# A change to a kernel

A Trainium2 kernel in raw Bass. Each change is traced through the code before it is run; then its result is given, and at the end why.

## The inputs

From the reference program:

~~~python
D_MODEL = 1024
BATCH = 1
SEQ = 1024
DEPTH = 2
N_EVEN = (DEPTH + 1) // 2
N_ODD = DEPTH // 2
N_DIR = 2
EPS = 1e-6
CONV_W = 4
SSD_WIDTH = D_MODEL
SSD_HEADDIM = 64
SSD_HEADS = SSD_WIDTH // SSD_HEADDIM
SSD_GROUPS = 4
SSD_HPG = SSD_HEADS // SSD_GROUPS
SSD_STATE = 128
SSD_XBC = SSD_WIDTH + 2 * SSD_GROUPS * SSD_STATE
SSD_CHUNK = 64
LRU_WIDTH = D_MODEL
LRU_BLOCKS = 16
LRU_BLOCK = LRU_WIDTH // LRU_BLOCKS
LRU_C = 8.0
CONV_CH = SSD_XBC + LRU_WIDTH
EVEN_IN = CONV_CH + SSD_WIDTH + LRU_WIDTH + N_DIR * SSD_HEADS
EVEN_MIX = SSD_WIDTH + LRU_WIDTH
HGRN_WIDTH = D_MODEL
HGRN_HEADDIM = 128
HGRN_HEADS = HGRN_WIDTH // HGRN_HEADDIM
HGRN_CHUNK = 32
HGRN_SCALE = HGRN_HEADDIM ** -0.5
ODD_IN = 5 * HGRN_WIDTH
D_FF = 4 * D_MODEL
kernel_name = 'hybrid_ssd_rglru_hgrn2_encoder'
~~~

The reference program's inputs, by name, type and shape:

~~~text
x: float32 [1, 1024, 1024]
even_w_in: float32 [1, 1024, 5152]
even_conv_w: float32 [1, 4, 3072]
even_conv_b: float32 [1, 3072]
ssd_a_log: float32 [1, 2, 16]
ssd_dt_bias: float32 [1, 2, 16]
ssd_d: float32 [1, 16]
ssd_norm_w: float32 [1, 1024]
lru_w_a: float32 [1, 2, 16, 64, 64]
lru_b_a: float32 [1, 2, 1024]
lru_w_x: float32 [1, 2, 16, 64, 64]
lru_b_x: float32 [1, 2, 1024]
lru_lambda: float32 [1, 2, 1024]
even_w_out: float32 [1, 2048, 1024]
odd_w_in: float32 [1, 1024, 5120]
hgrn_lb_logits: float32 [2, 1024]
hgrn_norm_w: float32 [1, 1024]
odd_w_out: float32 [1, 1024, 1024]
norm_mix: float32 [2, 1024]
norm_mlp: float32 [2, 1024]
mlp_w1: float32 [2, 1024, 4096]
mlp_w2: float32 [2, 4096, 1024]
norm_final: float32 [1024]
~~~

## The kernel

This version passes the check below. Parts that the changes do not touch are left out, as marked.

~~~python
import numpy as np
from contextlib import ExitStack, contextmanager
import concourse.bass as bass
from concourse import mybir
F32 = mybir.dt.float32
U32 = mybir.dt.uint32
F32R = mybir.dt.float32r
ACT = mybir.ActivationFunctionType
ALU = mybir.AluOpType
P = 128
S = 1024
D = 1024
KT = D // P
# ... lines 14 to 29 left out
class Gemm:
# ... lines 31 to 42 left out
    def load_pair(self, sp, i, wait=True):
        for s in range(2):
            if wait:
                sp.wait_ge(self.w_ready[s], i)
            sp.dma_start(self.raw[s][:], self.w[2 * i + s]).then_inc(self.raw_full[s], 16)
    def load(self, sp, first, end):
        with sp.Fori(first + 1, min(end + 1, self.pairs)) as i:
            self.load_pair(sp, i)
    def split_pair(self, pool, i, wait=True):
        for s in range(2):
# ... lines 53 to 57 left out
            pool.tensor_tensor(hi, self.raw[s][:], self.zero[:, 0:1].to_broadcast([P, KT * P]), ALU.add)\
# ... lines 59 to 61 left out
    def split(self, pool, first, end):
        with pool.Fori(first + 1, min(end + 1, self.pairs)) as i:
# ... lines 64 to 79 left out
def setup_phase(nc, io, c, g, x, x_full):
    with phase(nc, "su") as (ctx, sb, sem):
# ... lines 82 to 93 left out
        def _(sp):
            g.load_pair(sp, 0, wait=False)
            for dst, src in loads:
                sp.dma_start(dst, src).then_inc(loaded, 16)
            for k in range(KT):
                sp.dma_start(x[:, k, :], io["xT"][:, k, :]).then_inc(x_full[k], 16)
# ... lines 100 to 115 left out
        def _(dve):
# ... lines 117 to 129 left out
            dve.tensor_scalar(c["oml"][:], c["lb_e"][:], 0.25, 0.25, ALU.mult, ALU.add)
            dve.tensor_scalar(c["noml"][:], c["lb_e"][:], -0.25, -0.25, ALU.mult, ALU.add)
            dve.tensor_scalar(c["lnb"][:], c["lb_e"][:], -0.25, 0.75, ALU.mult, ALU.add)
            dve.tensor_scalar(c["hg_gain"][:], c["hgrn_norm"][:], 0.5, None, ALU.mult)
class Softplus:
# ... lines 135 to 140 left out
    def dve(self, dve, a_done, v_done, a_count, n):
# ... lines 142 to 148 left out
        step(dve.tensor_scalar(s, e, 2.0, None, ALU.add))
# ... lines 150 to 153 left out
        for d in (15, 13, 11, 9, 7, 5, 3):
            step(dve.scalar_tensor_tensor(out=e, in0=e, scalar=1.0 / d, in1=q, op0=ALU.add, op1=ALU.mult))
        step(dve.scalar_tensor_tensor(out=e, in0=e, scalar=1.0, in1=s, op0=ALU.add, op1=ALU.mult))
        step(dve.tensor_scalar(s, self.z, self.sign, 0.0, ALU.mult, ALU.max))
        step(dve.scalar_tensor_tensor(out=self.out, in0=e, scalar=2.0, in1=s, op0=ALU.mult, op1=ALU.add))
# ... lines 159 to 161 left out
def lru_phase(nc, io, c, g, hi, lo, psum):
    with phase(nc, "lr") as (ctx, sb, sem):
# ... lines 164 to 183 left out
        def _(sp):
            def rest(i, b, s, pair):
                if not (isinstance(i, int) and i == KT - 1):
                    g.load_pair(sp, pair)
                else:
                    g.load_pair(sp, KT)
# ... lines 190 to 250 left out
        def _(dve):
# ... lines 252 to 256 left out
            def conv(i, b, s, pair):
                dve.wait_ge(tap0, i + 1)
                for k in range(1, 4):
                    if k > 1:
                        dve.wait_ge(taps, i * 3 + (k - 1))
                    dve.scalar_tensor_tensor(out=u[b][:], in0=up[:, k:k + S], scalar=c["conv_w"][:, bass.ds(i, 1), k],
                                             in1=u[b][:], op0=ALU.mult, op1=ALU.add).then_inc(taps, 1)
            def rest(i, b, s, pair):
                for d in range(2):
                    dve.wait_ge(decay, i * 6 + (3 * d + 3))
                    dve.scalar_tensor_tensor(out=th[d][:], in0=a2[d][:], scalar=1.0, in1=th[d][:],
                                             op0=ALU.add, op1=ALU.mult).then_inc(q_done, 1)
                    dve.scalar_tensor_tensor(out=tx[d][:], in0=tx[d][:], scalar=1.0, in1=u[b][:],
                                             op0=ALU.add, op1=ALU.mult).then_inc(step, 1)
                for d in range(2):
# ... lines 272 to 277 left out
                    dve.tensor_tensor_scan(h[d][:, t], a[d][:, t], tx[d][:, t], 0.0, ALU.mult, ALU.add)\
                       .then_inc(step, 1)
                dve.wait_ge(step, i * 7 + 6)
                dve.tensor_tensor(h[0][:], h[0][:], h[1][:], ALU.add).then_inc(step, 1)
# ... lines 282 to 286 left out
def conv_phase(nc, io, c, g, hi, lo, psum, dt_t):
    with phase(nc, "cv") as (ctx, sb, sem):
# ... lines 289 to 293 left out
        XZ, BC, BASE = PAIRS_XZ, PAIRS_BC, PAIRS_LRU
# ... lines 295 to 298 left out
        def _(sp):
            with sp.Fori(0, XZ) as n:
                g.load_pair(sp, n + (BASE + 1))
# ... lines 302 to 312 left out
            with sp.Fori(0, BC - 1) as i:
                g.load_pair(sp, i + (BASE + XZ + 1))
                store_bc(i)
            g.load_pair(sp, BASE + XZ + BC)
            store_bc(BC - 1)
            g.load_pair(sp, BASE + XZ + BC + 1)
# ... lines 319 to 349 left out
        def conv_taps(dve, s, m, idx):
            dve.wait_ge(tap0[s], m + 1)
            for k in range(1, 4):
                if k > 1:
                    dve.wait_ge(taps[s], m * 3 + k)
                dve.scalar_tensor_tensor(out=acc[s][:], in0=up[s][:, k:k + S],
                                         scalar=c["conv_w"][:, bass.ds(idx, 1), k], in1=acc[s][:],
                                         op0=ALU.mult, op1=ALU.add).then_inc(taps[s], 1)
# ... lines 358 to 446 left out
def ssd_back_states_phase(nc, io, co, hb, psum):
    with phase(nc, "bs") as (ctx, sb, sem):
# ... lines 449 to 458 left out
        def _(sp):
            def load(cc, q):
                sp.dma_start(bt[q][:], io["bt_d"][cc]).then_inc(full[q], 16)
                sp.dma_start(xs[q][:], io["xs_d"][cc]).then_inc(full[q], 16)
            for j in range(LAST):
                if j >= 4:
                    sp.wait_ge(s_done, j - 3)
                load(LAST - j, j % 4)
# ... lines 467 to 489 left out
        def _(dve):
            dve.memset(hb[:, LAST, :], 0.0).then_inc(h_done, 2)
            def step(j, q, i):
# ... lines 493 to 501 left out
                dve.tensor_tensor(half(new), psum[q][:], half(new), ALU.add).then_inc(h_done, 1)
            steps(dve, step)
def ssd_phase(nc, io, c, co, hb, u, psum):
    with phase(nc, "sd") as (ctx, sb, sem):
# ... lines 506 to 549 left out
        def _(sp):
            def load(i, m):
                h, c_ = m % 2, 2 * i + m // 2
                t = bass.ds(c_ * P, P)
                for dst, src in ((bc[m][:], io["b_d"][2 * h:2 * h + 2, :, t].rearrange("g p t -> p g t")),
                                 (cc_[m][:], io["c_d"][2 * h:2 * h + 2, :, t].rearrange("g p t -> p g t")),
                                 (xs[m][:], io["xs_d"][c_][:, h * CW:(h + 1) * CW]),
                                 (bt[m][:], io["bt_d"][c_][:, h * 256:(h + 1) * 256]),
                                 (z[m][:], io["z_d"][4 * h:4 * h + 4, :, t].rearrange("k p t -> p k t"))):
                    sp.dma_start(dst, src).then_inc(full[m], 16)
            for m in range(4):
                load(0, m)
            with sp.Fori(1, TURNS) as i:
                for m in range(4):
                    sp.wait_ge(u_ok[m % 2], 2 * i + m // 2)
                    load(i, m)
# ... lines 566 to 651 left out
        def _(dve):
# ... lines 653 to 680 left out
            def back_(i, m):
# ... lines 682 to 691 left out
                dve.tensor_tensor(y[h][:], y[h][:], y2[h][:], ALU.add).then_inc(dstep, 1)
                dve.wait_ge(dstep, n + 3)
                dve.tensor_tensor(hf[:, h, :], psum[3][:, 0, :], hf[:, h, :], ALU.add).then_inc(hf_ok[h], 1)
                dve.wait_ge(dstep, n + 4)
                dve.tensor_tensor(y[h][:], psum[1][:, 1, :], y[h][:], ALU.add).then_inc(dstep, 1)
                dve.wait_ge(dx_ok[h], c_ + 1)
                dve.wait_ge(dstep, n + 5)
                dve.tensor_tensor(y[h][:], y[h][:], dx[h][:], ALU.add).then_inc(y_ok[h], 1)
# ... lines 700 to 724 left out
def rsqrt_steps(dve, done, n, v, r, t, src, inv_n):
# ... lines 726 to 730 left out
    step(dve.tensor_scalar(v, src, inv_n, EPS, ALU.mult, ALU.add))
    step(dve.tensor_scalar(t.bitcast(I32), v.bitcast(I32), 1, None, ALU.arith_shift_right))
    step(dve.tensor_scalar(r.bitcast(I32), t.bitcast(I32), -1.0, MAGIC, ALU.mult, ALU.add))
    for _ in range(4):
        step(dve.tensor_tensor(t, r, r, ALU.mult))
        step(dve.scalar_tensor_tensor(out=t, in0=t, scalar=-0.5, in1=v, op0=ALU.mult, op1=ALU.mult))
        step(dve.scalar_tensor_tensor(out=r, in0=t, scalar=1.5, in1=r, op0=ALU.add, op1=ALU.mult))
# ... lines 738 to 762 left out
def norm_phase(nc, c, src, groups, gain, hi, lo, psum, tag, load=None):
    per = KT // groups
    with phase(nc, tag) as (ctx, sb, sem):
# ... lines 766 to 780 left out
        def _(act):
            for k in range(KT):
# ... lines 783 to 787 left out
                if load is not None:
                    act.wait_ge(load[k], 16)
# ... lines 790 to 814 left out
        def _(dve):
# ... lines 816 to 818 left out
            for k in range(KT):
                if k % per > 0:
# ... lines 821 to 823 left out
                    dve.tensor_tensor(h[k % 4][:], h[(k - 1) % 4][:], h[k % 4][:], ALU.add).then_inc(added, 1)
# ... lines 825 to 842 left out
def gla_phase(nc, io, c, g, first, hi, lo, acc, rstd, psum):
    with phase(nc, "gl") as (ctx, sb, sem):
# ... lines 845 to 874 left out
        def slot(i, b, j):
            return (5 * b + j) % 2, 5 * i + (first + (5 * b + j) // 2)
# ... lines 877 to 883 left out
        def _(sp):
            for dst, n in ((scan0, "scan0"), (masks[0], "m_f"), (masks[1], "m_b")):
                sp.dma_start(dst[:], io[n]).then_inc(const_full, 16)
            def turn(n, i, b, cur, prev, prev2):
                if cur:
                    for p_ in ((1, 2, 3) if b == 0 else (4, 5)):
                        g.load_pair(sp, 5 * i + (first + p_))
# ... lines 891 to 904 left out
        def _(pool):
            g.split(pool, first, first + 5 * TURNS)
# ... lines 907 to 1067 left out
        def _(dve):
# ... lines 1069 to 1077 left out
            def turn(n, i, b, cur, prev, prev2):
# ... lines 1079 to 1125 left out
                if cur:
                    hd = bass.ds(n, 1)
                    for d in range(2):
                        dve.wait_ge(lg, 2 * n + d + 1)
                        dve.tensor_scalar(kk[d][:], kk[d][:], c["noml"][:, hd], c["oml"][:, hd], ALU.mult, ALU.add)\
                           .then_inc(kdone, 1)
                        t_ = slice(None) if d == 0 else slice(None, None, -1)
                        dve.tensor_tensor_scan(gs[d][:, t_], scan0[:], gs[d][:, t_], 0.0, ALU.mult, ALU.add)\
                           .then_inc(fsum, 1)
                    for d in range(2):
                        dve.wait_ge(fsum, 2 * n + d + 1)
                        if prev:
                            dve.wait_ge(wsum, n * 2)
                        dve.tensor_copy(tot[d][:], gs[d][:, 31 if d == 0 else 0::32]).then_inc(totd, 1)
                    for d in range(2):
                        dve.wait_ge(totd, 2 * n + d + 1)
                        a_ = d
                        xv = blocks(gs[d][:])[:, :, a_, :]
                        dve.tensor_tensor(xv, xv, tot[d][:, a_::2].unsqueeze(2).to_broadcast([P, NCH, 32]), ALU.subtract)\
                           .then_inc(xdone, 1)
                        if prev:
                            dve.wait_ge(wexp, n * 2)
                        dve.tensor_tensor(ws[d][:], tot[d][:, 1:2 * NCH - 2:2], tot[d][:, 2::2], ALU.add).then_inc(wsum, 1)
                    if prev:
                        dve.wait_ge(gated, n)
                    take(2, q[:], SCALE)
                if prev:
                    dve.wait_ge(wbc, n * 2 - 1)
                    dve.wait_ge(kv_ok, (n - 1) * 8 + 4)
                    fl = lambda ap: ap.rearrange("p v c -> p (v c)")
                    dve.tensor_tensor_scan(fl(m[0][:]), fl(wb[:]), fl(m[0][:]), 0.0, ALU.mult, ALU.add).then_inc(m_ok, 1)
                    kv_read(1, 1, Y, 3)
                    kv_read(1, 0, X, 4)
                    dve.wait_ge(wbc, n * 2)
                    dve.wait_ge(kv_ok, n * 8)
                    dve.tensor_tensor_scan(fl(m[1][:])[:, ::-1], fl(wb[:])[:, ::-1], fl(m[1][:])[:, ::-1], 0.0,
                                           ALU.mult, ALU.add).then_inc(m_ok, 1)
                if cur:
                    if prev:
                        dve.wait_ge(tr, n * 3)
                    take(3, v[:])
                    for d in range(2):
                        dve.wait_ge(en, 2 * n + d + 1)
                        dve.wait_ge(kdone, 2 * n + d + 1)
                        dve.tensor_tensor(kh[d][:], kh[d][:], kk[d][:], ALU.mult).then_inc(kh_ok, 1)
                    s, pair = slot(i, b, 2)
                    dve.wait_ge(g.psum_free[s], pair + 2)
                    for d in range(2):
                        dve.wait_ge(ep, 2 * n + d + 1)
                        dve.tensor_tensor(qh[d][:], qh[d][:], q[:], ALU.mult).then_inc(qh_ok, 1)
                    if prev2:
                        dve.wait_ge(o_ok, n - 1)
                    take(4, gate[b][:])
                    dve.wait_ge(gth, n + 1)
                    dve.scalar_tensor_tensor(out=gate[b][:], in0=q[:], scalar=1.0, in1=gate[b][:],
                                             op0=ALU.add, op1=ALU.mult).then_inc(gated, 1)
            turns(dve, turn)
def tail_phase(nc, io, c, g, x, acc, rstd, x_src, y_src, last, other, halves, first, gain, next_gain, store, psum, tag):
    with phase(nc, tag) as (ctx, sb, sem):
        t = [sb(f"t{s}", [P, S]) for s in range(2)]
        sq = sb("sq", [P, S])
        rms, rms_next = (RmsParts(c, lambda n, shape: sb(n + e, shape), lambda n: sem(n + e), sq[:], psum[2], psum[3])
                         for e in ("", "2"))
        y_full = [sem(f"y_full{s}") for s in range(2)]
        x_full = [sem(f"x_full{b}") for b in range(2)]
        (y_hi, y_ready, x_hi, x_ready, sq_done, acc_done, rstd_done, squared, hid_hi, hid_ready, stored) = (
            sem(n) for n in ("y_hi", "y_ready", "x_hi", "x_ready", "sq_done", "acc_done", "rstd_done",
                             "squared", "hid_hi", "hid_ready", "stored"))
        BL = FF // D
        PR = KT // 2
        BASE = first + halves * PR
        PAIRS = BASE + BL * 2 * PR
        (n_hi, n_lo), (h_hi, h_lo) = other, last
        block = ctx.enter_context(nc.Block())
        def stage_pairs(eng, body, start=0):
            with eng.Fori(start, PR) as i:
                for s in range(2):
                    body(i, s)
        @block.sync
        def _(sp):
            for k in range(KT):
                if k >= 2:
                    sp.wait_ge(y_ready, k - 1)
                sp.dma_start(t[k % 2][:], y_src[k]).then_inc(y_full[k % 2], 16)
                if k == 1:
                    g.load_pair(sp, first + 1)
            g.load(sp, first + 1, PAIRS)
            if next_gain is not None:
                for k in range(KT):
                    sp.wait_ge(g.psum_free[k % 2], PAIRS - PR + k // 2 + 2)
                    sp.dma_start(store[:, k, :], x[:, k, :]).then_inc(stored, 16)
                sp.wait_ge(stored, 16 * KT)
        @block.gpsimd
        def _(pool):
            g.split(pool, first, PAIRS)
        @block.tensor
        def _(pe):
            def out_pair(base, hi, lo, k_wait):
                g.tile(pe, base, 0, hi, lo, k_wait)
                g.tile(pe, base, 1, hi, lo)
                stage_pairs(pe, lambda i, s: g.tile(pe, i + base, s, hi, lo), 1)
            if halves == 2:
                out_pair(first, n_hi, n_lo, None)
            out_pair(BASE - PR, h_hi, h_lo, lambda k: pe.wait_ge(y_ready, k + 1))
            def spread(k):
                if k == PR:
                    rms.pe_spread(pe)
            def stage2(b, i, s):
                wait = (lambda k: pe.wait_ge(hid_ready, b * KT + (k + 1))) if s == 0 else None
                g.tile(pe, b * (2 * PR) + (i + (BASE + PR)), s, h_hi, h_lo, wait)
            g.tile(pe, BASE, 0, n_hi, n_lo, lambda k: pe.wait_ge(x_ready, k + 1))
            pe.wait_ge(acc_done, KT + 1)
            rms.pe_sums(pe, acc)
            g.tile(pe, BASE, 1, n_hi, n_lo, spread)
            stage_pairs(pe, lambda i, s: g.tile(pe, i + BASE, s, n_hi, n_lo), 1)
            stage_pairs(pe, lambda i, s: stage2(0, i, s))
            with pe.Fori(1, BL) as b:
                stage_pairs(pe, lambda i, s: g.tile(pe, b * (2 * PR) + (i + BASE), s, n_hi, n_lo))
                stage_pairs(pe, lambda i, s: stage2(b, i, s))
            pe.wait_ge(acc_done, 2 * KT + 2)
            if next_gain is None:
                rms_next.pe_sums(pe, acc)
                rms_next.pe_spread(pe)
        @block.scalar
        def _(act):
            def load_x(tiles):
                for q in tiles:
                    act.dma_start(x[:, q, :], x_src[:, q, :]).then_inc(x_full[q // 2 > 0], 16)
            if halves == 2:
                load_x(range(KT))
            for k in range(KT):
                act.wait_ge(y_full[k % 2], 16 * (k // 2 + 1))
                act.activation(h_hi[:, k, :], t[k % 2][:], ACT.Copy).then_inc(y_hi, 1)
                if halves == 1 and k >= KT // 2:
                    load_x(range(2 * k - KT, 2 * k - KT + 2))
            def norm_parts(i, s, pair, sums, gain):
                act.wait_ge(g.psum_free[s], i + (pair + 2))
                act.wait_ge(acc_done, 2 * i + (s + sums))
                if gain is not None:
                    act.activation(at(n_hi, 2 * i + s), at(x, 2 * i + s), ACT.Copy,
                                   scale=gain[:, bass.ds(2 * i + s, 1)]).then_inc(x_hi, 1)
                act.activation(sq[:], at(x, 2 * i + s), ACT.Square).then_inc(sq_done, 1)
            def hidden(b, i, s):
                n = b * KT + (2 * i + (s + 1))
                act.wait_ge(g.psum_free[s], b * (2 * PR) + (i + (BASE + 2)))
                act.activation(t[s][:], t[s][:], ACT.Square).then_inc(squared, 1)
                act.wait_ge(squared, n)
                act.activation(at(h_hi, 2 * i + s), t[s][:], ACT.Copy).then_inc(hid_hi, 1)
            stage_pairs(act, lambda i, s: norm_parts(i, s, BASE - PR, 1, gain))
            act.wait_ge(rms.spread_done, 1)
            act.activation(half(rstd[:]), psum[3][:], ACT.Copy).then_inc(rstd_done, 1)
            with act.Fori(0, BL) as b:
                stage_pairs(act, lambda i, s: hidden(b, i, s))
            stage_pairs(act, lambda i, s: norm_parts(i, s, PAIRS - PR, KT + 2, next_gain))
            if next_gain is None:
                act.wait_ge(rms_next.spread_done, 1)
                act.activation(half(rstd[:]), psum[3][:], ACT.Copy).then_inc(rstd_done, 1)
# ... lines 1283 to 1294 stand in the diff
                   .then_inc(g.psum_free[s], 1)
            def norm_parts(i, s, pair, parts, squares, sums, gain):
                add(i + pair, i, s)
                if gain is not None:
                    dve.wait_ge(x_hi, 2 * i + (s + 1 + parts))
                    dve.scalar_tensor_tensor(out=at(n_lo, 2 * i + s), in0=at(x, 2 * i + s),
                                             scalar=gain[:, bass.ds(2 * i + s, 1)],
                                             in1=at(n_hi, 2 * i + s).bitcast(F32),
                                             op0=ALU.mult, op1=ALU.subtract).then_inc(x_ready, 1)
                dve.wait_ge(sq_done, 2 * i + (s + 1 + squares))
                dve.wait_ge(acc_done, 2 * i + (s + sums))
                dve.tensor_tensor(acc[:], acc[:], sq[:], ALU.add).then_inc(acc_done, 1)
            def hidden(b, i, s):
                n = b * KT + (2 * i + (s + 1))
                dve.wait_ge(g.tile_done[s], b * (2 * PR) + (i + (BASE + 1)))
                dve.scalar_tensor_tensor(out=half(t[s][:]), in0=psum[s][:], scalar=0.0, in1=half(rstd[:]),
                                         op0=ALU.max, op1=ALU.mult).then_inc(g.psum_free[s], 1)
                dve.wait_ge(hid_hi, n)
                dve.tensor_tensor(at(h_lo, 2 * i + s), t[s][:], at(h_hi, 2 * i + s).bitcast(F32), ALU.subtract)\
                   .then_inc(hid_ready, 1)
# ... lines 1315 to 1329 stand in the diff
            dve.wait_ge(rstd_done, 1)
            def stage2(b, i, s):
                add(b * (2 * PR) + (i + (BASE + PR)), i, s)
            with dve.Fori(0, BL - 1) as b:
                stage_pairs(dve, lambda i, s: hidden(b, i, s))
                stage_pairs(dve, lambda i, s: stage2(b, i, s))
            stage_pairs(dve, lambda i, s: hidden(BL - 1, i, s))
            stage_pairs(dve, lambda i, s: norm_parts(i, s, PAIRS - PR, KT, KT, KT + 2, next_gain))
            dve.wait_ge(acc_done, 2 * KT + 2)
            if next_gain is None:
                rms_next.dve_roots(dve)
def final_phase(nc, x, rstd, gain, store, tag):
    with phase(nc, tag) as (ctx, sb, sem):
        done, stored = sem("done"), sem("stored")
        block = ctx.enter_context(nc.Block())
        @block.vector
        def _(dve):
            for k in range(KT):
                dve.scalar_tensor_tensor(out=x[:, k, :], in0=x[:, k, :], scalar=gain[:, k:k + 1], in1=rstd[:],
                                         op0=ALU.mult, op1=ALU.mult).then_inc(done, 1)
        @block.sync
        def _(sp):
            for k in range(KT):
                sp.wait_ge(done, k + 1)
                sp.dma_start(store[:, k, :], x[:, k, :]).then_inc(stored, 16)
            sp.wait_ge(stored, 16 * KT)
def at(t, k):
    return t[:, bass.ds(k, 1), :].rearrange("p k n -> p (k n)")
P_EVEN_OUT = PAIRS_IN
P_ODD_IN = P_EVEN_OUT + KT + FF // P
P_ODD_OUT = P_ODD_IN + 5 * GH // 2
CONST = dict(
    gains=[P, 5, KT], conv_w=[P, 24, 4], conv_b=[P, 24], gate_b=[P, KT, 4], dt_bias=[2 * HEADS, 1], ssd_norm=[P, KT],
    hgrn_norm=[P, KT], d_skip=[P, HEADS], ones=[P, P], ident=[P, P],
    a_exp=[P, 2 * HEADS], lb_e=[P, KT], lb_d=[P, KT], lru_rate=[P, 2, KT], lru_rate2=[P, 2, KT], lru_rate_n=[P, 2, KT],
    gate_bh=[P, KT, 4], oml=[P, KT], noml=[P, KT], lnb=[P, KT], hg_gain=[P, KT], zero=[P, 1])
TRIANGLES = ("m_ui", "m_us", "m_li", "m_ls")
SCRATCH = dict(yb_d=[KT, P, S], hg_d=[KT, P, S], z_d=[KT, P, S], xs_d=[CH, P, D], b_d=[G, P, S], c_d=[G, P, S],
               bt_d=[CH, P, G * N_ST], x_d=[P, KT, S])
def encoder(nc, io):
    with ExitStack() as ctx:
        psum = [ctx.enter_context(nc.psum_tensor(f"ps{b}", [P, NH, HALF], F32)) for b in range(4)]
        io = dict(io, **{n: nc.dram_tensor(n, shape, F32).ap() for n, shape in SCRATCH.items()})
        keep = lambda stack, n, shape, dt=F32, **side: stack.enter_context(nc.sbuf_tensor(n, shape, dt, **side))
        pair = lambda stack, n: tuple(keep(stack, f"{n}_{part}", [P, KT, S], F32R) for part in ("hi", "lo"))
        c = {n: keep(ctx, f"c_{n}", shape) for n, shape in CONST.items()}
        gain = lambda n: c["gains"][:, n, :]
        _, sb, sem = ctx.enter_context(phase(nc, "g"))
        g = Gemm(c, sb, sem, psum[0:2], io["w"], io["w"].shape[0] // 2)
        with ExitStack() as at_right:
            with ExitStack() as ssd:
                c.update({n: keep(ssd, f"c_{n}", [P, P]) for n in TRIANGLES})
                dt_t = keep(ssd, "dt_t", [2 * HEADS, S])
                co = {n: keep(ssd, f"co_{n}", [P, CH, 2 * HEADS]) for n in ("dt", "da", "w", "e", "tot", "cw")}
                with ExitStack() as proj:
                    h = pair(proj, "h0")
                    with nc.sbuf_tensor("x0", [P, KT, S], F32) as x:
                        x_full = [sem(f"x_full{k}") for k in range(KT)]
                        setup_phase(nc, io, c, g, x, x_full)
                        norm_phase(nc, c, x, 1, gain(0), *h, psum, "na", load=x_full)
                    lru_phase(nc, io, c, g, *h, psum)
                    conv_phase(nc, io, c, g, *h, psum, dt_t)
                ssd_coef_phase(nc, c, dt_t, co, psum)
                with nc.sbuf_tensor("hb", [P, CH, D], F32) as hb:
                    u = keep(at_right, "u", [P, KT, S], side="right")
                    ssd_back_states_phase(nc, io, co, hb, psum)
                    ssd_phase(nc, io, c, co, hb, u, psum)
            h = pair(ctx, "h")
            norm_phase(nc, c, u, G, c["ssd_norm"], *h, psum, "nu")
        rstd, acc = (keep(ctx, n, [P, S], side="right") for n in ("rstd", "acc"))
        with ExitStack() as even:
            y = pair(even, "y0")
            x = keep(even, "x1", [P, KT, S])
            tail_phase(nc, io, c, g, x, acc, rstd, io["xT"], io["yb_d"], y, h, 2, P_EVEN_OUT, gain(1), gain(2), io["x_d"],
                       psum, "te")
        gla_phase(nc, io, c, g, P_ODD_IN, *h, acc, rstd, psum)
        y = pair(ctx, "y1")
        x = keep(ctx, "x2", [P, KT, S])
        tail_phase(nc, io, c, g, x, acc, rstd, io["x_d"], io["hg_d"], y, h, 1, P_ODD_OUT, gain(3), None, None, psum, "to")
        final_phase(nc, x, rstd, gain(4), io["out"], "fi")
# ... lines 1410 to 1468 left out
~~~

## The check

Each version is built for the chip and then run in the instruction-level simulator with its race detector on. The run must end, and the outputs must be finite and agree with the reference within bounds. A version can fail by a data race, a semaphore race, a deadlock, NaN or inf, wrong values, a read of memory that it has not written, or a refusal by the build. The simulator fills memory that was never written with NaN and refuses most reads of bytes that still belong to an earlier tile.

## Change 1, to the kernel above

~~~diff
--- before.py
+++ after.py
@@ -1283,12 +1283,10 @@
         @block.vector
         def _(dve):
             dve.memset(acc[:], 0.0).then_inc(acc_done, 1)
-            for k in range(KT):
+            def split_y(k):
                 dve.wait_ge(y_hi, k + 1)
                 dve.tensor_tensor(h_lo[:, k, :], t[k % 2][:], h_hi[:, k, :].bitcast(F32), ALU.subtract)\
                    .then_inc(y_ready, 1)
-            dve.wait_ge(y_ready, KT)
-            dve.wait_ge(x_full[0], 2 * 16)
             def add(pair, i, s):
                 dve.wait_ge(g.tile_done[s], pair + 1)
                 dve.tensor_tensor(half2(x, 2 * i + s), psum[s][:], half2(x, 2 * i + s), ALU.add)\
@@ -1315,15 +1313,23 @@
                 dve.wait_ge(hid_ready, n)
             def last_half(i, s):
                 norm_parts(i, s, BASE - PR, 0, 0, 1, gain)
-            def first_half(i, s):
-                add(i + first, i, s)
-            body = first_half if halves == 2 else last_half
-            for s in range(2):
-                body(0, s)
-            dve.wait_ge(x_full[1], (KT - 2) * 16)
-            stage_pairs(dve, body, 1)
             if halves == 2:
+                for k in range(KT):
+                    split_y(k)
+                    if k % 2 == 0 and k < 4:
+                        dve.wait_ge(x_full[k // 2], (2, KT - 2)[k // 2] * 16)
+                    add(first + k // 2, k // 2, k % 2)
+                dve.wait_ge(y_ready, KT)
                 stage_pairs(dve, last_half)
+            else:
+                for k in range(KT):
+                    split_y(k)
+                dve.wait_ge(y_ready, KT)
+                dve.wait_ge(x_full[0], 2 * 16)
+                for s in range(2):
+                    last_half(0, s)
+                dve.wait_ge(x_full[1], (KT - 2) * 16)
+                stage_pairs(dve, last_half, 1)
             dve.wait_ge(acc_done, KT + 1)
             rms.dve_roots(dve)
             dve.memset(acc[:], 0.0).then_inc(acc_done, 1)
~~~

### Trace

1. The diff, hunk by hunk, all on the vector queue of `tail_phase`.
 - Hunk 1: the split loop becomes `split_y(k)`. It touches `t[k % 2]`, `h_hi`, `h_lo`, `y_hi` and `y_ready`. The waits `dve.wait_ge(y_ready, KT)` and `dve.wait_ge(x_full[0], 2 * 16)` leave this spot.
 - Hunk 2, removed: `first_half`, `body`, the peeled `body(0, s)`, the `x_full[1]` wait and `stage_pairs(dve, body, 1)`.
 - Hunk 2, `halves == 2`: one Python loop over k with `split_y(k)`, the `x_full` waits at k = 0 and k = 2, and `add(first + k // 2, k // 2, k % 2)`; then the `y_ready` wait and `stage_pairs(dve, last_half)`. It touches `psum[0:2]`, `x`, `g.tile_done` and `g.psum_free`.
 - Hunk 2, `else`: all splits, the `y_ready` wait, the `x_full[0]` wait, `last_half(0, s)`, the `x_full[1]` wait, then `last_half` from 1.

2. The `else` arm, used by the "to" call with `halves` = 1. The instruction order is splits 0 to 7, `y_ready` >= 8, `x_full[0]` >= 32, last halves (0,0) and (0,1), `x_full[1]` >= 96, last halves for i = 1, 2, 3. Formerly `body` was `last_half` here, with the same waits in the same places. The emitted stream is unchanged, so this arm adds no new access.

3. The `halves == 2` arm, indices. KT = 8 and PR = 4. For k = 0..7 the adds take (i, s) = (0,0), (0,1), (1,0), (1,1), (2,0), (2,1), (3,0), (3,1) with pair `first + i`. The old stream had the same eight adds. `add` waits `g.tile_done[s]` >= pair + 1: for k = 0 that is first + 1, for k = 4 first + 3, for k = 7 first + 4. The operand is `half2(x, 2 * i + s)`, here with a Python integer index. The body of `half2` is left out; the old peeled `body(0, s)` also gave it integers, and for k = 7 the tile index is 7, inside [P, KT, S].

4. Are x tiles landed before the adds? `load_x(range(KT))` sends tiles 0 and 1 to `x_full[0]` (32 in all) and tiles 2 to 7 to `x_full[1]` (96 in all). At k = 0 the wait is `x_full[0]` >= 2 * 16 = 32; at k = 2 it is `x_full[1]` >= 6 * 16 = 96. Both are the full totals. The Trainium skill, on DMA semaphores, says that only the full increment shows that all data has landed; for several transfers on one semaphore the full total shows the same. Closed by `(2, KT - 2)[k // 2] * 16`.

5. Do `t` and `h_lo` lose protection now that `y_ready` >= KT comes after the adds? The adds read PSUM and x, and write x. They touch neither `t` nor `h_lo`. The sync queue refills `t[k % 2]` only after `sp.wait_ge(y_ready, k - 1)`; for k = 2 this is y_ready >= 1, i.e. `split_y(0)` complete. The tensor queue reads `h_lo` only behind `pe.wait_ge(y_ready, k + 1)` in the second `out_pair`. Neither ordering depended on the moved wait. No race from the data side.

6. The vector queue is in order, so a blocked add now blocks every later split. Which events do the adds need, and do any of those need later splits? The tile for pair p needs its weights. They come by `g.load_pair(sp, p)` on the sync queue, then `g.split` on gpsimd, then `g.tile` on the tensor engine. Weight loads on the sync queue in this phase are:
 - inside the loop, after the `t` load of k = 1: `g.load_pair(sp, first + 1)`;
 - after the whole loop: `g.load(sp, first + 1, PAIRS)`, whose `Fori(first + 1 + 1, ...)` starts at pair first + 2.
 Is pair `first` available already? `first` is `PAIRS_IN`. `conv_phase` finishes with `g.load_pair(sp, BASE + XZ + BC + 1)`, and this phase's gpsimd `g.split(pool, first, PAIRS)` starts at first + 1, so pair `first` was loaded and split earlier. Pair first + 1 is loaded at k = 1. Pair first + 2 waits for the end of the sync loop.

7. The sync loop by hand. k = 0, 1: no wait. k = 2: y_ready >= 1. k = 3: >= 2. k = 4: >= 3. k = 5: >= 4. k = 6: >= 5. k = 7: `sp.wait_ge(y_ready, 6)`. The sixth increment of `y_ready` is that of `split_y(5)`.

8. The vector queue by hand.
 - k = 0: `split_y(0)`, y_ready 1; add of pair first, s = 0, weights present.
 - k = 1: `split_y(1)`, y_ready 2; add of pair first, s = 1.
 - k = 2: `split_y(2)`, y_ready 3; add of pair first + 1, s = 0. Its weights were requested on sync at k = 1, behind `self.w_ready[s]` >= first + 1 only, which the split of pair `first` supplies.
 - k = 3: `split_y(3)`, y_ready 4; add of pair first + 1, s = 1.
 - k = 4: `split_y(4)`, y_ready 5; add of pair first + 2, s = 0: `dve.wait_ge(g.tile_done[0], first + 3)`.
 - k = 5: `split_y(5)` would bring y_ready to 6, and stands behind the k = 4 add.

9. Can the k = 4 wait be met? `tile_done[0]` reaches first + 3 only when the tensor engine finishes pair first + 2, side 0. In `out_pair(first, n_hi, n_lo, None)` that is i = 2 of `stage_pairs(..., 1)`. The body of `g.tile` is left out, but its operand must be the split weights of pair first + 2. Gpsimd makes them from `self.raw[s]`, filled by `load_pair` with `raw_full` += 16. That load is issued only after the sync queue passes k = 7, which needs y_ready >= 6.
 The cycle is: vector add (k = 4) -> tile of pair first + 2 -> split of pair first + 2 -> load of pair first + 2 -> sync wait y_ready >= 6 -> `split_y(5)` -> vector add (k = 4).

10. Does another path break the cycle? The only other increment of `y_ready` would have to come from another instruction; `.then_inc(y_ready, 1)` stands only in `split_y`. No other queue here loads weights: the scalar queue issues only `load_x`, and gpsimd only splits. In the old code all eight splits ran before the first add, so y_ready reached 8 without any tile and the sync queue left its loop. That was the property the interleave removes.

11. Does scalar stall sooner? `y_hi` for k = 4 needs `y_full[0]` >= 48, met by the t loads of k = 0, 2, 4; the k = 4 load needs y_ready >= 3. For k = 6 it needs the load behind y_ready >= 5, which is met. Scalar then waits for the k = 7 tile. So `split_y(4)` is reached and the stall is at the k = 4 add.

12. Remaining places: `acc_done` starts at 1 by the memset and `last_half` follows as before; these are never reached in the "te" call. PSUM sides s = 0 and s = 1 are read after `tile_done` and freed by `add` in the same order, so no bank conflict is new.

13. Weighing: the data waits for x, t, h_lo and PSUM hold. The wait cycle in step 9 depends on no timing, since each queue is blocked by program order, and it occurs in the first tail phase before any output is stored. The forecast is a deadlock, with vector at `tile_done[0]` >= first + 3, sync at `y_ready` >= 6 and the tensor engine waiting for weights of pair first + 2.

Verdict before the run: it deadlocks (chance of passing: 3 in 100).

### Result

The version deadlocked.

~~~text
DeadlockException: Deadlock detected!
simulate(): machine quiescent with 14 timeline(s) still parked — deadlock:
  Core 0: PL waits for SP, SP waits for DVE, DVE waits for PE, PE waits for PL.
  The program has branches, so an instruction said to be still to come may never run.
  Core 0: PL is stuck at I-4248 (TensorTensor, kernel.py:58): g_w_raw_full0 (Sem100) is 368 and must be >= 384. SP I-4207 (DMACopy, kernel.py:47) would add 16, but comes 5 instructions after I-4194, where SP is stuck; 17 more instructions would add to it
~~~

## Trying a fix

Step 9 found this cycle. PL is the gpsimd split at raw_full0: 368 against 384 is one missing 16, the load of pair first + 2, which SP holds behind y_ready >= 6. The repair must issue pairs first + 2 and first + 3 inside the sync loop, only for halves == 2.

~~~diff
--- before.py
+++ after.py
@@ -1208,7 +1208,7 @@
                     sp.wait_ge(y_ready, k - 1)
                 sp.dma_start(t[k % 2][:], y_src[k]).then_inc(y_full[k % 2], 16)
-                if k == 1:
-                    g.load_pair(sp, first + 1)
-            g.load(sp, first + 1, PAIRS)
+                if k == 1 or (halves == 2 and k in (3, 5)):
+                    g.load_pair(sp, first + (k + 1) // 2)
+            g.load(sp, first + (3 if halves == 2 else 1), PAIRS)
             if next_gain is not None:
                 for k in range(KT):
~~~

Pair first + 2 now loads after t load 3 and pair first + 3 after t load 5, so the adds at k = 4 and k = 6 get their weights before later splits are needed. The remaining load starts at first + 4, so each pair loads once. The new risk is sync blocking on w_ready; likely that needs only earlier tiles, whose adds need t loads already issued. With halves == 1 the stream is unchanged. A pass is expected. Chance of passing: 90 in 100.

The patched version passed the check.

The run confirms that two early loads end the deadlock and that the whole interleave passes; the patched version was not run on a chip. The patch cures the fault and keeps every add. The cause's "must issue pairs first + 2 and first + 3" is too strong: once pair first + 2 is loaded, `split_y(5)` releases the loop before the k = 6 add. The extra load puts `t` loads 6 and 7 behind `w_ready` >= first + 3. Which pair the counter shows, and what a split waits for, rest on left-out lines.

## Why change 1 failed

Each queue stops at an unmet wait, so an instruction may wait only for work that does not depend on anything behind it in its own queue. The rule comes from the code. Before the change, the vector queue issued all eight splits ahead of its first add, so the sync loop could always finish and reach the bulk weight load. The same waits would hang a chip (not run); the Trainium skill's page on hangs lists unsatisfiable semaphore waits as a cause.

The trace in hindsight. The forecast of a deadlock was right. Step 9 decided it, with the counts of steps 7 and 8, and the message prints a ring of the same four engines.

Two phrases are loose or false. Step 12's "these are never reached" holds for `last_half`, but not for the memset that raises `acc_done` to 1, which stands before the first split and does run. Step 7 says "k = 0, 1: no wait". At k = 1 `load_pair` waits for `self.w_ready[s]` >= first + 1. Step 8 already states that wait, and it does not alter the cycle.

Step 6 rests partly on left-out lines for the earlier split of pair first, step 9 on the body of `g.tile`, and step 3 on `half2`. The failing run supports the dependence in step 9, since PE waits for PL and PL for SP. It stopped before the later adds and the last halves of step 12. The patched version ran them and passed, which agrees with steps 2 to 5 on the data waits and the `else` arm.

To carry over. When a wait is moved ahead of instructions whose increments release another queue, follow what the wait needs through every queue. If that chain reaches a wait on one of those increments, count the increments issued before the moved wait; if they are too few, the queues deadlock. Here the waits were those of the adds on matmul tiles, and the work held back was the weight load of pair first + 2.
